# A change to a kernel

A Trainium2 kernel in raw Bass. Each change is traced through the code before it is run; then its result is given, and at the end why.

## The inputs

From the reference program:

~~~python
D_MODEL = 2048
BATCH = 1
SEQ = 256
DEPTH = 1
DEC_BATCH = 8
DEC_SEQ = 8
PAST_LEN = 2048
PAGE_SIZE = 128
HEAD_DIM = 128
POOL_WINDOWS = (2, 4, 8, 16)
N_POOL_GROUPS = len(POOL_WINDOWS)
POOL_WIDTH = D_MODEL // 4
POOL_GROUP_DIM = POOL_WIDTH // N_POOL_GROUPS
POOL_HIST = max(POOL_WINDOWS) - 1
CONV_WIDTH = 3 * D_MODEL // 8
N_CONV_HEADS = CONV_WIDTH // HEAD_DIM
SHORT_CONV = 3
SGU_WIDTH = 3 * D_MODEL // 8
N_SGU_HEADS = SGU_WIDTH // HEAD_DIM
SGU_HEAD_DIM = HEAD_DIM
CHUNK = 128
MIX_WIDTH = POOL_WIDTH + CONV_WIDTH + SGU_WIDTH
IN_WIDTH = POOL_WIDTH + 3 * CONV_WIDTH + 2 * SGU_WIDTH
D_FF = 11 * D_MODEL // 4
FFN_CONV = 3
EPS = 1e-6
kernel_name = "hybrid_pool_shortconv_chunkgmlp_decoder_step"
_drawn_inputs = setup_inputs
def setup_inputs(seed: int = 0) -> dict:
    key = jax.random.key(seed)
    ks = jax.random.split(key, 24)
    f32 = jnp.float32
    nrm = lambda k, shape, scale: (jax.random.normal(k, shape, f32) * scale)
    gain = lambda k, shape: 1.0 + 0.05 * jax.random.normal(k, shape, f32)
    return {
        "x_prompt": nrm(ks[0], (BATCH, SEQ, D_MODEL), 1.0),
        "x_sample": nrm(ks[1], (DEC_BATCH, DEC_SEQ, D_MODEL), 1.0),
        "state_pool": nrm(ks[2], (DEPTH, DEC_BATCH, POOL_HIST, POOL_WIDTH), 1.0),
        "state_conv": nrm(ks[3], (DEPTH, DEC_BATCH, SHORT_CONV - 1, CONV_WIDTH), 1.0),
        "state_ffn": nrm(ks[4], (DEPTH, DEC_BATCH, FFN_CONV - 1, D_FF), 1.0),
        "g_mix_pre": gain(ks[5], (DEPTH, D_MODEL)),
        "g_mix_post": gain(ks[6], (DEPTH, D_MODEL)),
        "g_ffn_pre": gain(ks[7], (DEPTH, D_MODEL)),
        "g_ffn_post": gain(ks[8], (DEPTH, D_MODEL)),
        "w_in": nrm(ks[9], (DEPTH, D_MODEL, IN_WIDTH), D_MODEL ** -0.5),
        "pool_w": nrm(ks[10], (DEPTH, N_POOL_GROUPS, POOL_GROUP_DIM, POOL_GROUP_DIM), POOL_GROUP_DIM ** -0.5),
        "pool_scale": gain(ks[11], (DEPTH, POOL_WIDTH)),
        "conv_w": nrm(ks[12], (DEPTH, SHORT_CONV, CONV_WIDTH), SHORT_CONV ** -0.5),
        "sgu_norm": gain(ks[13], (DEPTH, SGU_WIDTH)),
        "sgu_w": nrm(ks[14], (DEPTH, N_SGU_HEADS, CHUNK, CHUNK), CHUNK ** -0.5),
        "sgu_b": gain(ks[15], (DEPTH, N_SGU_HEADS, CHUNK)),
        "w_out": nrm(ks[16], (DEPTH, MIX_WIDTH, D_MODEL), MIX_WIDTH ** -0.5),
        "ffn_up": nrm(ks[17], (DEPTH, D_MODEL, 2 * D_FF), D_MODEL ** -0.5),
        "ffn_conv_w": nrm(ks[18], (DEPTH, FFN_CONV, D_FF), FFN_CONV ** -0.5),
        "ffn_conv_b": nrm(ks[19], (DEPTH, D_FF), 0.02),
        "ffn_down": nrm(ks[20], (DEPTH, D_FF, D_MODEL), D_FF ** -0.5),
    }
def setup_inputs(seed=0):
    import zlib
    import numpy as np
    out = dict(_drawn_inputs(seed))
    spreads = {}
    factors = {'pool_scale': 3.035, 'ffn_conv_b': 4.976, 'sgu_b': 2.771}
    for name, (base, spread) in spreads.items():
        noise = np.random.default_rng([zlib.crc32(name.encode()), seed]).standard_normal(out[name].shape)
        drawn = base * np.exp(spread * noise) if base else spread * noise
        out[name] = __import__('jax').numpy.asarray(drawn.astype(out[name].dtype))
    for name, factor in factors.items():
        out[name] = (out[name] * factor).astype(out[name].dtype)
    return out
~~~

## The kernel

This version passes the check below. Parts that the changes do not touch are left out, as marked.

~~~python
from contextlib import ExitStack
import concourse.bass as bass
from concourse import mybir
F32 = mybir.dt.float32
F32R = mybir.dt.float32r
ACT = mybir.ActivationFunctionType
ALU = mybir.AluOpType
P = 128
EPS = 1e-6
WINDOWS = (2, 4, 8, 16)
def hybrid_layer(nc, x_prompt, x_sample, state_pool, state_conv, state_ffn, g_mix_pre, g_mix_post,
                 g_ffn_pre, g_ffn_post, w_in, pool_w, pool_scale, conv_w, sgu_norm, sgu_w, sgu_b,
                 w_out, ffn_up, ffn_conv_w, ffn_conv_b, ffn_down,
                 y_prompt, y_sample, new_pool_prompt, new_pool_sample, new_conv_prompt,
                 new_conv_sample, new_ffn_prompt, new_ffn_sample, new_chunk_v):
    SEQ, D = x_prompt.shape[1:]
    NB, TB = x_sample.shape[:2]
    TS = NB * TB
    T = SEQ + TS
    KD = D // P
    NPOOL = len(WINDOWS)
    NCONV = conv_w.shape[2] // P
    NSGU = sgu_norm.shape[1] // P
    NF = ffn_conv_b.shape[1] // P
    PH = state_pool.shape[2]
    CH = state_conv.shape[2]
    GROUPS = 4
    NG = NF // GROUPS
    TT = [(0, P), (P, P), (2 * P, TS)]
# ... lines 30 to 34 left out
    M_CONV, M_SGU = NPOOL, NPOOL + NCONV
    READY = [0, M_SGU, M_SGU + 1, 1, M_SGU + 2, M_SGU + 3, 2, M_SGU + 4, M_SGU + 5, 3] + \
            [M_CONV + j for j in range(NCONV)]
    C_V = NSGU
    C_POOL = 2 * NSGU
    C_CONV = C_POOL + NPOOL
    C_OUT = C_CONV + 3 * NCONV
    C_FFN = C_OUT + KD
    PER_GROUP = 2 * NG + KD
    QD = D // 512
    WIDE = KD - 4
    PIECES = [(0, 4), (4, NG - 8), (NG - 4, 4)]
    TILES = (2, 0, 1)
    LP = PH + SEQ
    WP = PH + TB
    ZP = LP + NB * WP
    LC = CH + SEQ
    WC = CH + TB
    ZC = LC + NB * WC
    YC = ZC - CH
    CHUNK_B, TILE_B = KD * P * 4, T * 4
    at = {}
    top = [(nc.sbuf_base + 31) // 32 * 32]
    def region(name, size):
        at[name] = top[0]
        top[0] += (size + 31) // 32 * 32
# ... lines 61 to 73 left out
    def sb(name, shape, dt=F32, where=None, plus=0):
        return nc.alloc_sbuf_tensor_at(name, shape, dt, offset=at[where or name] + plus)
# ... lines 76 to 85 left out
    ones = sb("ones", [P, P])
# ... lines 87 to 89 left out
    acc = sb("acc", [P, T])
    sq = sb("sq", [P, T])
# ... lines 92 to 125 left out
    HW = T + TS
# ... lines 127 to 131 left out
    y_tok = sb("y_tok", [P, 3, D], where="a_hi")
    f_tok = [sb(f"f_tok{n}", [P, 512], where="a_hi" if n < 8 else "m_lo",
                plus=24576 + 2048 * n if n < 8 else NG * TILE_B) for n in range(3 * (QD - 1))]
# ... lines 135 to 153 left out
    X_PARTS = [(0, 2), (2, 2), (4, 2), (6, 2), (8, 4), (12, 4)]
    BY_ACT = 2
    W_AFTER = (0, 2, 4, 6, 8, 12)
    X_PART = [n for n, (k0, nk) in enumerate(X_PARTS) for _ in range(nk)]
    with ExitStack() as ctx:
        def sem(name):
            return ctx.enter_context(nc.semaphore(name))
        mm = [ctx.enter_context(nc.psum_tensor(f"mm{i}", [P, 512], F32)) for i in range(2)]
        tb = [ctx.enter_context(nc.psum_tensor(f"tb{i}", [P, 512], F32)) for i in range(6)]
# ... lines 163 to 200 left out
        squared = sem("squared")
# ... lines 202 to 206 left out
        dstep = sem("dstep")
# ... lines 208 to 225 left out
        f_gained = sem("f_gained")
        turned = sem("turned")
        x_blocks = sem("x_blocks")
        taken = sem("taken")
        rows_done = sem("rows_done")
        lows_out = sem("lows_out")
        s_full = sem("s_full")
        rest_done = sem("rest_done")
        gain_b_in = sem("gain_b_in")
        row_squared = sem("row_squared")
        y_done = sem("y_done")
        y_factors = sem("y_factors")
        v_stored = sem("v_stored")
        hist_stored = sem("hist_stored")
        stored = sem("stored")
        SUMMED = [1, 2, 1 + KD, 2 + KD, 1 + KD + WIDE]
        UNITS = sorted([((6, 6, 7, 9, 10, 11)[3 * k4 + i], "f", k4, i) for k4 in range(QD - 2)
                        for i in range(3)] +
                       [(8, "state", n, 0) for n in range(2)])
        UNITS += [(WIDE, "f", QD - 2, i) for i in range(3)]
        BLOCKS = [(i, b, a) for i, (t0, nt) in enumerate(TT) for b in range(nt // 32) for a in range(P // 32)]
        PER_CHUNK = 4
        assert len(BLOCKS) <= PER_CHUNK * (WIDE - 2)
        Y_ORDER = [(k4, TILES[x]) for x in range(3) for k4 in range(QD)]
        def tile(t, k, n=1):
            return t[:, k * T:(k + n) * T] if type(k) is int else t[:, bass.ds(k * T, n * T)]
        EARLY = 2
        def copied(k):
            return x_copied[k % 2], k // 2 + 1
        def h_tile(i, lo, hi):
            flat = h_hi[:, :, :].rearrange("p k c -> p (k c)")
            return flat[:, i * HW + lo:i * HW + hi] if type(i) is int else \
                flat[:, bass.ds(i * HW + lo, hi - lo)]
        def col(k):
            return vec[:, k:k + 1] if type(k) is int else vec[:, bass.ds(k, 1)]
        def samples(t, start, width, lo, hi):
            return t[:, start:start + NB * width].rearrange("p (b w) -> p b w", b=NB)[:, :, lo:hi]
        V_MIX_PRE, V_MIX_POST, V_FFN_PRE, V_FFN_POST = 0, KD, 2 * KD, 3 * KD
        V_CONV = 4 * KD
        V_SGU = V_CONV + 3 * NCONV
        V_POOL = V_SGU + NSGU
        V_FCONV = V_POOL + NPOOL
        V_FBIAS = V_FCONV + 3 * NF
# ... lines 269 to 286 left out
        def stage(q):
            yield q.dma_start(pool_raw[:, :, :], state_pool[0].rearrange("b r (g c) -> (b r) g c", c=P))
            yield q.dma_start(conv_raw[:, :], state_conv[0].rearrange("b r (j c) -> j (b r) c", c=P))
            yield q.dma_start(sgu_raw[:, :, :], sgu_w[0].rearrange("h q s -> q h s"))
            sf = state_ffn[0].rearrange("b r (j c) -> j (b r) c", c=P)
            for n in range(6):
                m = min(8, NF - 8 * n)
                yield q.dma_start(ffn_raw[0:16 * m, n, :], sf[8 * n:8 * n + m])
            yield q.dma_start(pool_w_sb[:, :, :], pool_w[0].rearrange("g c d -> c g d"))
            yield q.dma_start(sgu_bias[:, :, :],
                              sgu_b.rearrange("a h q -> a (h q)").to_broadcast([P, NSGU * P]))
        N_VECS, N_STAGED = 6 + 3, 3 + 6 + 2
        win_v = w_in[0].rearrange("(k p) n -> p k n", p=P)
        def load_w(q, n):
            k0, nk = X_PARTS[n]
            q.dma_start(raw[:, 2 * k0 * P:2 * (k0 + nk) * P].rearrange("p (k c) -> p k c", c=2 * P),
                         win_v[:, k0:k0 + nk, U0 * P:(U0 + 2) * P]).then_inc(w_in_part[n], 16)
        block = ctx.enter_context(nc.Block())
        @block.sync
        def _(sp):
# ... lines 307 to 309 left out
            def wcols(view, b):
                return view[:, :, b * P:(b + 1) * P] if type(b) is int else view[:, :, bass.ds(b * P, P)]
            def load(q, e, src, blocks=KD, width=P, first=False):
                if not first:
                    sp.wait_ge(w_hi_done, 4 * q + 2 * e - 3)
                off = (q % 2) * (2 * KD * P) + e * KD * P
                dst = raw[:, off:off + blocks * P] if type(q) is int else \
                    raw[:, bass.ds(off, blocks * P)]
                sp.dma_start(dst.rearrange("p (k c) -> p k c", c=width), src).then_inc(landed[e], 16)
            xp = x_prompt[0].rearrange("(t p) d -> p t d", p=P)
            def load_x(n):
                k0, nk = X_PARTS[n]
                cs = slice(k0 * P, (k0 + nk) * P)
                sp.dma_start(x_tok[:, 0:2, cs], xp[:, :, cs]).then_inc(x_in[n], 16)
                sp.dma_start(x_tok[0:TS, 2, cs],
                             x_sample.rearrange("b t d -> (b t) d")[:, cs]).then_inc(x_in[n], 16)
            for n in range(len(X_PARTS)):
                load_x(n)
# ... lines 328 to 350 left out
            def store_states():
                sp.wait_ge(states_done, 1)
                sp.dma_start(new_pool_prompt[0, 0].rearrange("r (g c) -> g r c", c=P),
                             state_out[0:NPOOL * PH, 0, :]).then_inc(stored, 16)
                for g in range(NPOOL):
                    sp.dma_start(new_pool_sample[0, :, PH - TB:PH, g * P:(g + 1) * P],
                                 state_out[(g % 2) * TS:(g % 2 + 1) * TS, 1 + g // 2, :]).then_inc(stored, 16)
                sp.dma_start(new_conv_prompt[0, 0].rearrange("r (j c) -> j r c", c=P),
                             state_out[0:NCONV * CH, 3, :]).then_inc(stored, 16)
                sp.dma_start(new_conv_sample[0].rearrange("b r (j c) -> j (b r) c", c=P),
                             state_out[0:NCONV * NB * CH, 4, :]).then_inc(stored, 16)
            n_stored = NPOOL + 3
            for c in range(6):
                sp.wait_ge(w_lo_done, 2 * (C_FFN - 4 + c) + 2)
                sp.wait_ge(w_hi_done, 2 * (C_FFN - 2 + c) + 1)
                off = ((C_FFN + c) % 4) * KD * P
                sp.dma_start(raw[:, off:off + KD * P].rearrange("p (k c) -> p k c", c=P),
# ... lines 368 to 370 left out
            def load_group(g, n_pairs, i0=0):
                with sp.Fori(i0, NG) as i:
                    q = C_FFN // 2 + g * (PER_GROUP // 2) + i
                    load(q, 0, wcols(up, g * NG + i))
                    load(q, 1, wcols(up, NF + g * NG + i))
                with sp.Fori(0, n_pairs) as i:
                    q = C_FFN // 2 + g * (PER_GROUP // 2) + NG + i
                    for e in range(2):
                        rows = down[:, g * NG:(g + 1) * NG] if type(g) is int else \
                            down[:, bass.ds(g * NG, NG)]
                        load(q, e, rows[:, :, bass.ds((2 * i + e) * P, P)], NG)
            load_group(0, KD // 2, 3)
            with sp.Fori(1, GROUPS - 1) as g:
                load_group(g, KD // 2)
            load_group(GROUPS - 1, WIDE // 2)
            for j, (k0, nk) in enumerate(PIECES):
                k0 += (GROUPS - 1) * NG
                load(q_end + j // 2, j % 2, down[:, k0:k0 + nk, WIDE * P:D], 4 * nk, 512)
            sp.wait_ge(w_lo_done, 4 * q_end)
            sp.dma_start(gain[:, :], g_ffn_post[:, WIDE * P:D].to_broadcast([P, 512])).then_inc(gain_b_in, 16)
            sp.wait_ge(taken, 1 + max(n for n, u in enumerate(UNITS) if u[1] == "state"))
            sp.dma_start(new_ffn_prompt[0, 0].rearrange("r (j c) -> j r c", c=P),
                         ffn_out[0:NF * CH, 0, :]).then_inc(stored, 16)
            nf = new_ffn_sample[0].rearrange("b r (j c) -> j (b r) c", c=P)
            for n in range(6):
                m = min(8, NF - 8 * n)
                sp.dma_start(nf[8 * n:8 * n + m], ffn_out[0:16 * m, 1 + n, :]).then_inc(stored, 16)
            n_stored += 7
            for n, (k4, i) in enumerate(Y_ORDER):
                t0, nt = TT[i]
                cs = slice(k4 * 512, (k4 + 1) * 512)
                sp.wait_ge(y_done, n + 1)
                dst = y_prompt[0, t0:t0 + P, cs] if i < 2 else \
                    y_sample.rearrange("b t d -> (b t) d")[:, cs]
                sp.dma_start(dst, y_tok[0:nt, i, cs]).then_inc(stored, 16)
                n_stored += 1
            sp.wait_ge(stored, 16 * n_stored)
        @block.tensor
        def _(pe):
            def passes(out, e, k, hi, lo, start, stop, ready_hi=None, ready_lo=None, w=None):
                o = (e * KD + k) * P if w is None else (2 * k + e) * P if w == "both" else k * P
                s = slice(o, o + P)
                whi, wlo = (w_hi, w_lo) if w in (None, "both") else w
                hi = h_tile(k, 0, T) if hi is h_hi else tile(hi, k)
                if ready_hi:
                    pe.wait_ge(*ready_hi)
                pe.matmul(out, whi[:, s], hi, start=start, stop=False)
                pe.matmul(out, wlo[:, s], hi, start=False, stop=False)
                if ready_lo:
                    pe.wait_ge(*ready_lo)
                return pe.matmul(out, whi[:, s], tile(lo, k), start=False, stop=stop)
            def chunk(q, e, hi, lo, order, ready_hi=None, ready_lo=None, beside=None, bank=None,
                      hurry=False, w=None):
                pe.wait_ge(w_lo_done, 4 * q + 2 * e + 2 - hurry)
                if bank is None and (type(q) is not int or q >= 1):
                    pe.wait_ge(drained[e], q)
                out = (bank or mm[e])[:, 0:T]
                for n, k in enumerate(order):
                    if hurry and n == KD // 2:
                        pe.wait_ge(w_lo_done, 4 * q + 2 * e + 2)
                    for small in (beside or {}).get(n, ()):
                        small()
                    last = passes(out, e, k, hi, lo, n == 0, n == len(order) - 1,
                                  ready_hi and ready_hi(n), ready_lo and ready_lo(n), w)
                last.then_inc(used, 1)
            def pair(q, hi, lo, order, ready_hi=None, ready_lo=None):
                for e in range(2):
                    chunk(q, e, hi, lo, order, ready_hi, ready_lo)
            def token_sums(n):
                pe.wait_ge(summed, SUMMED[n])
                if n:
                    pe.wait_ge(r_done, n - (n > 2))
                if n == 3:
                    pe.wait_ge(f_scaled, KD)
                tiles = TT if n == 4 else [(0, P), (P, P), (T - P, P)]
                bank = mm[1] if n == 4 else tb[5]
                parts = [acc, sq] if n == 4 else [acc]
                if n == 4:
                    pe.wait_ge(squared, 2 * KD + WIDE)
                for i, (t0, nt) in enumerate(tiles):
                    for part in parts:
                        last = pe.matmul(bank[0:nt, i:i + 1], part[:, t0:t0 + nt], ones[:, 0:1],
                                         start=(part is acc), stop=(part is parts[-1]))
                last.then_inc(total, 1)
            def out_sums(part):
                if part is acc:
                    pe.wait_ge(summed, SUMMED[2])
                    pe.wait_ge(r_done, 2)
                else:
                    pe.wait_ge(squared, KD)
                for i, t0 in enumerate((0, P, T - P)):
                    last = pe.matmul(tb[5][:, i:i + 1], part[:, t0:t0 + P], ones[:, 0:1],
                                     start=(part is acc and i == 0), stop=(part is sq and i == 2))
                if part is sq:
                    last.then_inc(total, 1)
            def stay_warm(n):
                for _ in range(n):
                    pe.matmul(tb[4][:, 0:T], w_hi[:, 0:P], w_hi[:, 0:T], start=True, stop=True)
            def spread_r(n):
                pe.wait_ge(diag_done, n + 1)
                pe.matmul(tb[5][:, 64:64 + P], ones[:, :], diag[:, 0, :], start=True, stop=True)
                pe.matmul(tb[5][:, 64 + P:64 + SEQ], ones[:, :], diag[:, 1, :], start=True, stop=True)
                pe.matmul(tb[5][:, 64 + SEQ:64 + T], ones[:, :], diag[:, 2, P - TS:P],
                          start=True, stop=True).then_inc(spread, 1)
            def keep_warm(n):
                for _ in range(n):
                    pe.matmul(tb[5][:, 0:T], warm[:, 0:P], warm[:, :], start=True, stop=True)
# ... lines 478 to 480 left out
            def turn_x(k):
                n = X_PART[k]
                if k == X_PARTS[n][0]:
                    pe.wait_ge(x_in[n], 32)
                if k >= 6:
                    pe.wait_ge(*copied(k - 6))
                if k == 0:
                    pe.wait_ge(x_padded, 1)
                for t0, nt in TT:
                    last = pe.transpose(tb[k % 6][:, t0:t0 + P], x_tok[:, t0 // P, k * P:(k + 1) * P],
                                        ident[:, :])
                last.then_inc(x_turned, 1)
# ... lines 493 to 495 left out
            AHEAD = 3
# ... lines 497 to 534 left out
            def corners():
                pe.wait_ge(tril_done, 1)
                pe.wait_ge(sel_done, 1)
                pe.matmul(tb[0][0:TS, 0:NSGU * TB], sel[:, :], ws[0:TB, :, 0:TB],
                          start=True, stop=True).then_inc(corner_mm, 1)
            chunk(1, 0, a_hi, a_lo, order)
            chunk(1, 1, a_hi, a_lo, order)
# ... lines 542 to 550 left out
            def pool_map(g):
                pe.wait_ge(pooled_done, g + 1)
                if g:
                    pe.wait_ge(m_lo_done, READY.index(g - 1) + 1)
                pe.matmul(tb[4][:, 0:T], pool_w_sb[:, g, :], pooled[:, :], start=True,
                          stop=True).then_inc(pool_mm, 1)
            def turn_v(j):
                if j >= 2:
                    pe.wait_ge(v_tok_done, j - 1)
                for i, (t0, n) in enumerate(TT):
                    last = pe.transpose(tb[j % 2][0:n, i * P:(i + 1) * P],
                                        f[:, (NSGU + j) * T + t0:(NSGU + j) * T + t0 + n], ident[:, :])
                last.then_inc(v_turned, 1)
            def gate_v(j):
                pe.wait_ge(v_tok_done, j + 1)
                if j >= 2:
                    pe.wait_ge(mix_ready, j - 1)
                out = tb[2 + j % 2]
                for i in range(2):
                    pe.matmul(out[:, i * P:(i + 1) * P], v_tok[:, j % 2, i * P:(i + 1) * P],
                              ws[:, j, :], start=True, stop=True)
                pe.matmul(out[:, SEQ:T], vs_tok[:, j * P:(j + 1) * P],
                          bd[:, j, :, :].rearrange("s b q -> s (b q)"), start=True,
                          stop=True).then_inc(sgu_mm, 1)
            def mixers(g):
                j = 2 * g
                return {1: [lambda: turn_v(j)], 2: [lambda: turn_v(j + 1)], 5: [lambda: pool_map(g)],
                        8: [lambda: gate_v(j)], 10: [lambda: gate_v(j + 1)]}
# ... lines 579 to 608 left out
            def up_pairs(g, i0):
                with pe.Fori(i0, NG) as i:
                    pair(C_FFN // 2 + g * (PER_GROUP // 2) + i, a_hi, a_lo, order)
            def ready_h(done, g):
                return lambda n: {0: (done, g * NG + NG - 1), NG - 1: (done, g * NG + NG)}.get(n)
            def down_pairs(g):
                with pe.Fori(0, KD // 2) as i:
                    pair(C_FFN // 2 + g * (PER_GROUP // 2) + NG + i, h_hi, m_lo, range(NG),
                         ready_h(h_hi_done, g), ready_h(h_lo_done, g))
# ... lines 618 to 642 left out
            def turn_unit(n):
# ... lines 644 to 656 left out
                else:
                    pe.wait_ge(f_gained, 4 * k4 + 4)
                    t0, nt = TT[i]
                    for k in range(4):
# ... lines 661 to 665 left out
            def seed_rows(i):
                t0 = TT[i][0]
                for j in range(4):
                    o = (WIDE + j) * T + t0
                    pe.matmul(row_bank[i][:, j * P:(j + 1) * P], f[:, o:o + P], ident[:, :],
                              start=(j == 0), stop=False, is_transpose=True)
            def add_samples():
                for j in range(4):
                    o = (WIDE + j) * T + SEQ
                    pe.matmul(mm[0][0:TS, j * P:(j + 1) * P], f[:, o:o + TS], ident[:, :],
                              start=False, stop=False)
# ... lines 677 to 708 left out
            for j in range(len(PIECES)):
                pe.wait_ge(w_lo_done, 4 * q_end + 2 * j + 2)
                last = rows(2, j)
                if j == 2:
                    last.then_inc(rows_done, 1)
                if j == 1:
                    add_samples()
                last = rows(0, j)
                if j == 2:
                    last.then_inc(rows_done, 1)
                if j == 0:
                    for n, u in enumerate(UNITS):
# ... lines 721 to 725 left out
            for j in range(len(PIECES)):
                last = rows(1, j)
            last.then_inc(rows_done, 1)
        @block.scalar
        def _(act):
# ... lines 731 to 734 left out
            def split_half(c, h, dst, base=0):
                off = (c % 4) * KD * P + h * (KD * P // 2)
                d = base + h * (KD * P // 2)
                act.wait_ge(landed[c % 2], 16 * (c // 2))
                act.activation(dst[:, d:d + KD * P // 2], raw[:, off:off + KD * P // 2],
                               ACT.Copy).then_inc(w_hi_done, 1)
            def split_hi(q, e, blocks=KD):
                act.wait_ge(landed[e], 16 * q)
                if type(q) is not int or q >= 1:
                    act.wait_ge(used, 2 * q + e - 1)
                off = (q % 2) * (2 * KD * P) + e * KD * P
                half = blocks * P // 2
                for h in range(2):
                    o = off + h * half
                    src = raw[:, o:o + half] if type(q) is int else raw[:, bass.ds(o, half)]
                    d = e * KD * P + h * half
                    act.activation(w_hi[:, d:d + half], src, ACT.Copy).then_inc(w_hi_done, 1)
            def root(n):
                act.wait_ge(meaned, n + 1)
                act.activation(cols[:, 1, 0:3], cols[:, 0, 0:3], ACT.Sqrt).then_inc(rooted, 1)
            def keep_r(n):
                act.wait_ge(spread, n + 1)
                dst = r_x if n == 0 else r_v
                act.activation(dst[:, :], tb[5][:, 64:64 + T], ACT.Copy).then_inc(r_done, 1)
            def split_part(n, done):
                k0, nk = X_PARTS[n]
                act.wait_ge(w_in_part[n], 16)
                o = slice(2 * k0 * P, 2 * (k0 + nk) * P)
                act.activation(w_hi[:, o], raw[:, o], ACT.Copy).then_inc(done, 1)
# ... lines 764 to 774 left out
            def keep_u(c, j, e):
                act.wait_ge(used, c + 1)
                act.activation(tile(uT, j), mm[e][:, 0:T], ACT.Copy).then_inc(drained[e], 1)
# ... lines 778 to 791 left out
            def pool_hi(g):
                act.wait_ge(pool_mm, g + 1)
                act.activation(tile(m_hi, g), tb[4][:, 0:T], ACT.Copy,
                               scale=col(V_POOL + g)).then_inc(m_hi_done, 1)
            def take_v(j):
                act.wait_ge(v_turned, j + 1)
                if j >= 2:
                    act.wait_ge(sgu_mm, j - 1)
                act.activation(v_tok[:, j % 2, :], tb[j % 2][:, 0:SEQ], ACT.Copy)
                act.activation(vs_tok[:, j * P:(j + 1) * P], tb[j % 2][0:TS, SEQ:SEQ + P],
                               ACT.Copy).then_inc(v_tok_done, 1)
            def sgu_hi(j):
                act.wait_ge(mix_ready, j + 1)
                act.activation(tile(m_hi, M_SGU + j), tile(vT, NSGU + j), ACT.Copy).then_inc(m_hi_done, 1)
# ... lines 806 to 825 left out
            def take_out(c, m, e):
                act.wait_ge(used, c + 1)
                act.wait_ge(summed, SUMMED[1] + m)
                act.activation(sq[:, :], mm[e][:, 0:T], ACT.Square).then_inc(squared, 1)
                act.activation(tile(f, m), mm[e][:, 0:T], ACT.Copy,
                               scale=col(V_MIX_POST + m)).then_inc(drained[e], 1)
# ... lines 832 to 859 left out
            act.wait_ge(used, C_FFN)
            act.wait_ge(summed, SUMMED[2])
            act.activation(sq[:, :], mm[1][:, 0:T], ACT.Square).then_inc(squared, 1)
            split_half(C_FFN + 2, 0, up_w[0][0])
            root(2)
# ... lines 865 to 867 left out
            for k in range(KD):
                act.wait_ge(x1_done, k + 1)
                act.activation(tile(a_hi, k), tile(xT, k), ACT.Copy,
                               scale=col(V_FFN_PRE + k)).then_inc(a_hi_done, 1)
                act.activation(tile(f, k), tile(xT, k), ACT.Square).then_inc(squared, 1)
                if k in (10, 13):
                    split_half(C_FFN + 3, (k - 10) // 3, up_w[1][0])
# ... lines 875 to 879 left out
            def up_step(g, i, n, early=False, blocks=KD):
                q = C_FFN // 2 + g * (PER_GROUP // 2) + i
                if early and i:
                    split_hi(C_FFN // 2 + EARLY + 1, i - 1)
                if not early:
                    split_hi(q + 1, 0, blocks)
                act.wait_ge(conv_done, n + 1)
                act.activation(gel[:, 0:SEQ], yf[:, 0:SEQ], ACT.Gelu_apprx_tanh, bias=col(V_FBIAS + n))
                act.activation(gel[:, SEQ:T].rearrange("p (b t) -> p b t", b=NB),
                               samples(yf, LC, WC, 0, TB), ACT.Gelu_apprx_tanh,
                               bias=col(V_FBIAS + n)).then_inc(gelu_done, 1)
                act.wait_ge(h_ready, n + 1)
                act.activation(h_tile(i, 0, T), val[:, :], ACT.Copy).then_inc(h_hi_done, 1)
                if not early:
                    split_hi(q + 1, 1, blocks)
            def up_steps(g, i0=0):
                with act.Fori(i0, NG - 1) as i:
                    up_step(g, i, g * NG + i)
                up_step(g, NG - 1, g * NG + NG - 1, blocks=NG)
            def group(g, last):
# ... lines 900 to 907 left out
                def take_unit(n):
# ... lines 909 to 911 left out
                    if what == "f":
                        act.activation(f_tok[3 * k4 + i][0:nt, :], bank[0:nt, :], ACT.Copy).then_inc(taken, 1)
                    elif k4 == 0:
                        act.activation(ffn_out[0:NF * CH, 0, :], bank[0:NF * CH, 0:P], ACT.Copy)
                        act.activation(ffn_out[:, 1:4, :].rearrange("p a c -> p (a c)"),
                                       bank[:, P:4 * P], ACT.Copy).then_inc(taken, 1)
                    else:
                        act.activation(ffn_out[:, 4:6, :].rearrange("p a c -> p (a c)"),
# ... lines 920 to 922 left out
                def split_wide(j):
                    act.wait_ge(landed[j % 2], 16 * (q_end + j // 2))
                    if j == 1:
                        act.wait_ge(x_blocks, len(BLOCKS))
                    else:
                        act.wait_ge(used, 2 * q_end - 1 + j // 2)
                    dst, base = ((w_hi, 0), (wx_hi, 0), (w_hi, KD * P))[j]
                    off = ((q_end + j // 2) % 2) * (2 * KD * P) + (j % 2) * KD * P
                    half = PIECES[j][1] * 256
                    for h in range(2):
                        act.activation(dst[:, base + h * half:base + (h + 1) * half],
                                       raw[:, off + h * half:off + (h + 1) * half],
                                       ACT.Copy).then_inc(w_hi_done, 1)
                act.preload_act_table(ACT.Sqrt)
                for m in range(WIDE):
# ... lines 938 to 945 left out
                    act.wait_ge(drained[m % 2], qd + m // 2 + 1)
                    act.wait_ge(summed, SUMMED[3] + m)
                    act.activation(sq[:, :], tile(f, m), ACT.Square).then_inc(squared, 1)
                    act.wait_ge(squared, 2 * KD + m + 1)
                    act.activation(tile(f, m), tile(f, m), ACT.Copy,
                                   scale=col(V_FFN_POST + m)).then_inc(f_gained, 1)
# ... lines 952 to 956 left out
            def square_rows(x):
                i = TILES[x]
                nt = TT[i][1]
                if i == 2:
                    act.wait_ge(s_full, 1)
                    rows = f_tok[11][0:TS, :]
                else:
                    act.wait_ge(rows_done, x + 1)
                    rows = tb[4 + i][:, :]
                act.activation(junk[0:nt, :], rows, ACT.Square,
                               accum_out=ssq[0:nt, i:i + 1]).then_inc(row_squared, 1)
                act.wait_ge(row_squared, x + 1)
                act.wait_ge(rest_done, 1)
                act.activation(cols[0:nt, 1, i:i + 1], ssq[0:nt, i:i + 1], ACT.Sqrt, scale=1.0 / D,
                               bias=rest[0:nt, i:i + 1]).then_inc(rooted, 1)
            def copy_lows():
                act.wait_ge(rows_done, 1)
                act.activation(s_low[:, :], mm[0][TS:P, :], ACT.Copy).then_inc(lows_out, 1)
            for i in range(EARLY + 1):
                up_step(0, i, i, early=True)
            up_steps(0, EARLY + 1)
            group(0, False)
            with act.Fori(1, GROUPS - 1) as g:
                up_steps(g)
                group(g, False)
            up_steps(GROUPS - 1)
            group(GROUPS - 1, True)
            act.wait_ge(gain_b_in, 16)
            copy_lows()
            for x in range(3):
                square_rows(x)
        @block.vector
        def _(dve):
            def split_half(c, h, hi, lo, base=0):
                off = (c % 4) * KD * P + h * (KD * P // 2)
                d = slice(base + h * (KD * P // 2), base + (h + 1) * (KD * P // 2))
                dve.wait_ge(w_hi_done, 2 * c + h + 1)
                dve.tensor_tensor(lo[:, d], raw[:, off:off + KD * P // 2], hi[:, d].bitcast(F32),
                                  ALU.subtract).then_inc(w_lo_done, 1)
            def split_lo(q, e, blocks=KD):
                off = (q % 2) * (2 * KD * P) + e * KD * P
                half = blocks * P // 2
                for h in range(2):
                    dve.wait_ge(w_hi_done, 4 * q + 2 * e + h + 1)
                    o = off + h * half
                    src = raw[:, o:o + half] if type(q) is int else raw[:, bass.ds(o, half)]
                    d = slice(e * KD * P + h * half, e * KD * P + (h + 1) * half)
                    dve.tensor_tensor(w_lo[:, d], src, w_hi[:, d].bitcast(F32),
                                      ALU.subtract).then_inc(w_lo_done, 1)
            steps = [0]
            def step(ins):
                steps[0] += 1
                ins.then_inc(dstep, 1)
                dve.wait_ge(dstep, steps[0])
# ... lines 1011 to 1032 left out
            def split_part(n, hi_done, done):
                k0, nk = X_PARTS[n]
                dve.wait_ge(hi_done, n - 1 if n >= 2 else n + 1)
                o = slice(2 * k0 * P, 2 * (k0 + nk) * P)
                dve.tensor_tensor(w_lo[:, o], raw[:, o], w_hi[:, o].bitcast(F32), ALU.subtract).then_inc(done, 1)
# ... lines 1038 to 1074 left out
            def fill_zz(g, c, e):
                dve.wait_ge(used, c + 1)
                if g:
                    dve.wait_ge(zz_free, g)
                dve.tensor_copy(samples(zz, LP, WP, 0, PH), pool_hist[:, g, :, :])
                dve.tensor_tensor(zz[:, PH:LP], mp[e], r_x[:, 0:SEQ], ALU.mult)
                dve.tensor_tensor(samples(zz, LP, WP, PH, WP), ms[e],
                                  r_x[:, SEQ:T].rearrange("p (b t) -> p b t", b=NB),
                                  ALU.mult).then_inc(drained[e], 1)
                dve.wait_ge(drained[e], c // 2 + 1)
# ... lines 1085 to 1104 left out
            def pool_lo(g):
                dve.wait_ge(m_hi_done, READY.index(g) + 1)
                dve.scalar_tensor_tensor(out=tile(m_lo, g), in0=tb[4][:, 0:T], scalar=col(V_POOL + g),
                                         in1=tile(m_hi, g).bitcast(F32), op0=ALU.mult,
                                         op1=ALU.subtract).then_inc(m_lo_done, 1)
# ... lines 1110 to 1123 left out
            def gate_lo(j):
                dve.wait_ge(m_hi_done, READY.index(M_SGU + j) + 1)
                dve.tensor_tensor(tile(m_lo, M_SGU + j), tile(f, NSGU + j),
                                  tile(m_hi, M_SGU + j).bitcast(F32), ALU.subtract).then_inc(m_lo_done, 1)
# ... lines 1128 to 1157 left out
                    def head_step(ins):
                        made[0] += 1
                        ins.then_inc(dstep, 1)
                        dve.wait_ge(dstep, made[0] + 2 * PER_HEAD * i)
# ... lines 1162 to 1204 left out
            def add_out_square(m):
                dve.wait_ge(squared, m + 1)
                dve.wait_ge(summed, SUMMED[1] + m)
                dve.tensor_tensor(acc[:, :], acc[:, :], sq[:, :], ALU.add).then_inc(summed, 1)
            add_out_square(0)
            add_out_square(1)
# ... lines 1211 to 1230 left out
            def scale_out(k):
                dve.tensor_tensor(tile(f, k), tile(f, k), tb[5][:, 64:64 + T],
                                  ALU.mult).then_inc(f_scaled, 1)
            def add_x(k):
                dve.wait_ge(f_scaled, k + 1)
                dve.tensor_tensor(tile(xT, k), tile(xT, k), tile(f, k), ALU.add).then_inc(x1_done, 1)
            def x1_lo(k):
                dve.wait_ge(a_hi_done, KD + k + 1)
                dve.scalar_tensor_tensor(out=tile(a_lo, k), in0=tile(xT, k), scalar=col(V_FFN_PRE + k),
                                         in1=tile(a_hi, k).bitcast(F32), op0=ALU.mult,
                                         op1=ALU.subtract).then_inc(a_lo_done, 1)
            AHEAD = 3
# ... lines 1243 to 1251 left out
            def fold(n):
                return dve.tensor_tensor(tile(f, 0, n), tile(f, 0, n), tile(f, n, n), ALU.add)
            q0 = C_FFN // 2
            dve.wait_ge(spread, 3)
            for h in range(2):
                split_half(C_FFN + 3, h, *up_w[1])
            dve.wait_ge(squared, 2 * KD)
            step(fold(KD // 2))
            for h in range(2):
                split_half(C_FFN + 4, h, w_hi, w_lo)
            step(fold(KD // 4))
            step(fold(KD // 8))
            dve.tensor_tensor(acc[:, :], tile(f, 0), tile(f, 1), ALU.add).then_inc(summed, 1)
            stats(3, D)
            for h in range(2):
# ... lines 1267 to 1270 left out
            def up_step(g, i, n, early=False, blocks=KD):
                q = C_FFN // 2 + g * (PER_GROUP // 2) + i
                gate_mm, val_mm = (tb[0:4] + [tb[4], mm[1]])[2 * i:2 * i + 2] if early else mm
                dve.wait_ge(used, 2 * q + 1)
                dve.wait_ge(zf_free, n + 1)
                dve.tensor_copy(samples(zf, LC, WC, 0, CH),
                                ffn_hist[:, bass.ds(n * (NB * CH), NB * CH)]
                                .rearrange("p (b r) -> p b r", b=NB))
                dve.tensor_tensor(zf[:, CH:LC], gate_mm[:, 0:SEQ], r_v[:, 0:SEQ], ALU.mult)
                dve.tensor_tensor(samples(zf, LC, WC, CH, WC),
                                  gate_mm[:, SEQ:T].rearrange("p (b t) -> p b t", b=NB),
                                  r_v[:, SEQ:T].rearrange("p (b t) -> p b t", b=NB),
                                  ALU.mult).then_inc(drained[0], 1)
                dve.wait_ge(drained[0], q + 1)
                dve.tensor_scalar(yf[:, 0:YC], zf[:, 0:YC], col(V_FCONV + n), None,
                                  ALU.mult).then_inc(dstep, 1)
                dve.wait_ge(dstep, block_base + PER_BLOCK * n + 1)
                dve.scalar_tensor_tensor(out=yf[:, 0:YC], in0=zf[:, 1:1 + YC], scalar=col(V_FCONV + NF + n),
                                         in1=yf[:, 0:YC], op0=ALU.mult, op1=ALU.add).then_inc(dstep, 1)
                dve.wait_ge(dstep, block_base + PER_BLOCK * n + 2)
                dve.scalar_tensor_tensor(out=yf[:, 0:YC], in0=zf[:, 2:2 + YC],
                                         scalar=col(V_FCONV + 2 * NF + n), in1=yf[:, 0:YC],
                                         op0=ALU.mult, op1=ALU.add).then_inc(conv_done, 1)
                if early and i:
                    split_lo(C_FFN // 2 + EARLY + 1, i - 1)
                if not early:
                    split_lo(q + 1, 0, blocks)
                dve.wait_ge(used, 2 * q + 2)
                dve.tensor_tensor(val[:, :], val_mm[:, 0:T], r_v[:, :], ALU.mult).then_inc(drained[1], 1)
                dve.wait_ge(drained[1], q + 1)
                dve.wait_ge(gelu_done, n + 1)
                dve.tensor_tensor(val[:, :], val[:, :], gel[:, :], ALU.mult).then_inc(h_ready, 1)
                dve.wait_ge(h_hi_done, n + 1)
                if type(g) is int and g == GROUPS - 1:
                    dve.tensor_tensor(h_tile(i, T, HW), val[:, SEQ:T], h_tile(i, SEQ, T).bitcast(F32),
                                      ALU.subtract)
                dve.tensor_tensor(tile(m_lo, i), val[:, :], h_tile(i, 0, T).bitcast(F32),
                                  ALU.subtract).then_inc(h_lo_done, 1)
                dve.wait_ge(h_lo_done, n + 1)
                if not early:
                    split_lo(q + 1, 1, blocks)
            def add_down(q, e, m):
                dve.wait_ge(used, 2 * q + e + 1)
                dve.tensor_tensor(tile(f, m), mm[e][:, 0:T], tile(f, m), ALU.add).then_inc(drained[e], 1)
            def up_steps(g, i0=0):
                with dve.Fori(i0, NG - 1) as i:
                    up_step(g, i, g * NG + i)
                up_step(g, NG - 1, g * NG + NG - 1, blocks=NG)
            def group(g, last):
                dve.wait_ge(f_zeroed, 1)
                qd = C_FFN // 2 + g * (PER_GROUP // 2) + NG
                if not last:
# ... lines 1323 to 1329 left out
                    return
                def add_square(m):
                    dve.wait_ge(squared, 2 * KD + m + 1)
                    dve.wait_ge(summed, SUMMED[3] + m)
                    dve.tensor_tensor(acc[:, :], acc[:, :], sq[:, :], ALU.add).then_inc(summed, 1)
                def split_wide(j):
                    dst, base = ((w_lo, 0), (wx_lo, 0), (w_lo, KD * P))[j]
                    his = (w_hi, wx_hi, w_hi)[j]
                    off = ((q_end + j // 2) % 2) * (2 * KD * P) + (j % 2) * KD * P
                    half = PIECES[j][1] * 256
                    for h in range(2):
                        dve.wait_ge(w_hi_done, 4 * q_end + 2 * j + h + 1)
                        d = slice(base + h * half, base + (h + 1) * half)
                        dve.tensor_tensor(dst[:, d], raw[:, off + h * half:off + (h + 1) * half],
                                          his[:, d].bitcast(F32), ALU.subtract).then_inc(w_lo_done, 1)
                dve.wait_ge(spread, 4)
                step(dve.memset(acc[:, :], 0.0))
                step(dve.memset(ssq[:, :], 0.0))
                def turn_block(i, b, a):
                    t0 = TT[i][0] + 32 * b
                    dve.transpose(
                        y_tok[32 * b:32 * b + 32, i, :].rearrange("p (k c) -> p k c", c=P)[:, :, 32 * a:32 * a + 32],
                        xT[32 * a:32 * a + 32, :].rearrange("p (k t) -> p k t", t=T)[:, :, t0:t0 + 32]
                        ).then_inc(x_blocks, 1)
                for m in range(WIDE):
                    add_down(qd + m // 2, m % 2, m)
                    if m:
                        add_square(m - 1)
                    if m < WIDE - 2:
                        split_lo(qd + m // 2 + 1, m % 2, NG)
                    else:
                        split_wide(m - WIDE + 2)
                    for block in BLOCKS[PER_CHUNK * m:PER_CHUNK * m + PER_CHUNK]:
                        turn_block(*block)
                split_wide(2)
            for i in range(EARLY + 1):
                up_step(0, i, i, early=True)
            up_steps(0, EARLY + 1)
            group(0, 0)
            with dve.Fori(1, GROUPS - 1) as g:
                up_steps(g)
                group(g, 0)
            up_steps(GROUPS - 1)
            steps[0] += PER_BLOCK * NF
            group(GROUPS - 1, 1)
            dve.wait_ge(total, 5)
            dve.tensor_scalar(rest[:, 0:3], mm[1][:, 0:3], 1.0 / D, EPS, ALU.mult,
                              ALU.add).then_inc(rest_done, 1)
            dve.wait_ge(rest_done, 1)
            def mean_of(x):
                i = TILES[x]
                nt = TT[i][1]
                dve.wait_ge(row_squared, x + 1)
                step(dve.scalar_tensor_tensor(out=cols[0:nt, 0, i:i + 1], in0=ssq[0:nt, i:i + 1],
                                              scalar=1.0 / D, in1=rest[0:nt, i:i + 1], op0=ALU.mult,
                                              op1=ALU.add))
            def factor_of(x):
                i = TILES[x]
                nt = TT[i][1]
                v, root, r, t = (cols[0:nt, y, i:i + 1] for y in range(4))
                dve.wait_ge(rooted, 5 + x)
                step(dve.reciprocal(r, root))
                step(dve.scalar_tensor_tensor(out=t, in0=r, scalar=-0.5, in1=r, op0=ALU.mult, op1=ALU.mult))
                step(dve.tensor_tensor(t, t, v, ALU.mult))
                dve.scalar_tensor_tensor(out=r, in0=t, scalar=1.5, in1=r, op0=ALU.add,
                                         op1=ALU.mult).then_inc(y_factors, 1)
                dve.wait_ge(y_factors, x + 1)
            def gain_rows(x):
                i = TILES[x]
                nt = TT[i][1]
                mine = f_tok[9 + i][0:nt, :]
                step(dve.tensor_tensor(mine, mine if i == 2 else tb[4 + i][:, :], gain[0:nt, :], ALU.mult))
            def leave(*pieces):
                for k4, i in pieces:
                    nt = TT[i][1]
                    piece = y_tok[0:nt, i, k4 * 512:(k4 + 1) * 512]
                    dve.scalar_tensor_tensor(out=piece, in0=f_tok[3 * k4 + i][0:nt, :],
                                             scalar=cols[0:nt, 2, i:i + 1],
                                             in1=piece, op0=ALU.mult, op1=ALU.add).then_inc(y_done, 1)
            dve.wait_ge(gain_b_in, 16)
            dve.wait_ge(lows_out, 1)
            dve.tensor_tensor(f_tok[11][0:TS, :], mm[0][0:TS, :], s_low[:, :], ALU.add).then_inc(s_full, 1)
            dve.wait_ge(taken, len(UNITS))
            mean_of(0)
            gain_rows(0)
            factor_of(0)
            mean_of(1)
            gain_rows(1)
            factor_of(1)
            leave(*Y_ORDER[0:2 * QD])
            mean_of(2)
            gain_rows(2)
            factor_of(2)
            leave(*Y_ORDER[2 * QD:])
        @block.gpsimd
        def _(pool):
            own = sem("own")
            steps = [0]
            def step(ins):
                steps[0] += 1
                ins.then_inc(own, 1)
                pool.wait_ge(own, steps[0])
            pool.dma_start(new_pool_sample[0, :, 0:PH - TB, :],
                           state_pool[0, :, TB:PH, :]).then_inc(hist_stored, 16)
            step(pool.memset(ident[:, :], 0.0))
            pool.memset(ones[:, :], 1.0)
            pool.affine_select(out=ident[:, :], in_=ident[:, :], compare_op=ALU.not_equal, fill=1.0,
                               base=0, pattern=[[-1, P]], channel_multiplier=1).then_inc(consts, 1)
            for g, w in enumerate(WINDOWS):
                pool.memset(icnt[:, g, w - 1:16], 1.0 / w)
                for t in range(w - 1):
                    pool.memset(icnt[:, g, t:t + 1], 1.0 / (t + 1))
            def add_square(src, first, last):
                dst = acc if first else sq
                ins = pool.tensor_tensor(dst[:, :], src, src, ALU.mult)
                step(ins)
                if not first:
                    ins = pool.tensor_tensor(acc[:, :], acc[:, :], sq[:, :], ALU.add)
                    if last:
                        ins.then_inc(summed, 1)
                    else:
                        step(ins)
# ... lines 1452 to 1494 left out
            for k in range(1, KD):
                pool.wait_ge(f_scaled, k + 1)
                pool.tensor_tensor(tile(xT, k), tile(xT, k), tile(f, k), ALU.add).then_inc(x1_done, 1)
            pool.wait_ge(summed, SUMMED[3])
            pool.memset(f[:, :], 0.0).then_inc(f_zeroed, 1)
            def save_zf(g, i, n):
                pool.wait_ge(drained[0], C_FFN // 2 + g * (PER_GROUP // 2) + i + 1)
                pool.tensor_copy(ffn_tail_p[:, bass.ds(n * CH, CH)], zf[:, LC - CH:LC])
                pool.tensor_copy(ffn_tail_s[:, bass.ds(n * (NB * CH), NB * CH)]
                                 .rearrange("p (b r) -> p b r", b=NB),
                                 samples(zf, LC, WC, WC - CH, WC)).then_inc(zf_free, 1)
# ... lines 1506 to 1509 left out
_INS = ['x_prompt', 'x_sample', 'state_pool', 'state_conv', 'state_ffn', 'g_mix_pre', 'g_mix_post',
        'g_ffn_pre', 'g_ffn_post', 'w_in', 'pool_w', 'pool_scale', 'conv_w', 'sgu_norm', 'sgu_w',
        'sgu_b', 'w_out', 'ffn_up', 'ffn_conv_w', 'ffn_conv_b', 'ffn_down']
def kernel(**inputs):
# ... lines 1514 to 1519 left out
    for name in _INS:
        a = _np.ascontiguousarray(inputs[name])
        arrays[f"in_{name}_dram"] = a
        args.append(nc.dram_tensor(f"in_{name}_dram", a.shape, _mybir.dt.from_np(a.dtype),
# ... lines 1524 to 1530 left out
    for i, shape in enumerate(outs):
        args.append(nc.dram_tensor(f"out_{i}_dram", tuple(shape), _mybir.dt.float32,
# ... lines 1533 to 1537 left out
~~~

## The check

Each version is built for the chip and then run in the instruction-level simulator with its race detector on. The run must end, and the outputs must be finite and agree with the reference within bounds. A version can fail by a data race, a semaphore race, a deadlock, NaN or inf, wrong values, a read of memory that it has not written, or a refusal by the build. The simulator fills memory that was never written with NaN and refuses most reads of bytes that still belong to an earlier tile.

## Change 1, to the kernel above

~~~diff
--- before.py
+++ after.py
@@ -238,7 +238,7 @@
         v_stored = sem("v_stored")
         hist_stored = sem("hist_stored")
         stored = sem("stored")
-        SUMMED = [1, 2, 1 + KD, 2 + KD, 1 + KD + WIDE]
+        SUMMED = [1, 2, 1 + KD, 2 + KD, 2 + KD + WIDE]
         UNITS = sorted([((6, 6, 7, 9, 10, 11)[3 * k4 + i], "f", k4, i) for k4 in range(QD - 2)
                         for i in range(3)] +
                        [(8, "state", n, 0) for n in range(2)])
@@ -398,13 +398,13 @@
             n_stored += 7
             for n, (k4, i) in enumerate(Y_ORDER):
                 t0, nt = TT[i]
-                cs = slice(k4 * 512, (k4 + 1) * 512)
+                cs = slice(k4 * 512, (k4 + 1) * 512 - (n == len(Y_ORDER) - 1) * 256)
                 sp.wait_ge(y_done, n + 1)
                 dst = y_prompt[0, t0:t0 + P, cs] if i < 2 else \
                     y_sample.rearrange("b t d -> (b t) d")[:, cs]
                 sp.dma_start(dst, y_tok[0:nt, i, cs]).then_inc(stored, 16)
                 n_stored += 1
-            sp.wait_ge(stored, 16 * n_stored)
+            sp.wait_ge(stored, 16 * (n_stored + 1))
         @block.tensor
         def _(pe):
             def passes(out, e, k, hi, lo, start, stop, ready_hi=None, ready_lo=None, w=None):
@@ -444,13 +444,9 @@
                     pe.wait_ge(f_scaled, KD)
                 tiles = TT if n == 4 else [(0, P), (P, P), (T - P, P)]
                 bank = mm[1] if n == 4 else tb[5]
-                parts = [acc, sq] if n == 4 else [acc]
-                if n == 4:
-                    pe.wait_ge(squared, 2 * KD + WIDE)
                 for i, (t0, nt) in enumerate(tiles):
-                    for part in parts:
-                        last = pe.matmul(bank[0:nt, i:i + 1], part[:, t0:t0 + nt], ones[:, 0:1],
-                                         start=(part is acc), stop=(part is parts[-1]))
+                    last = pe.matmul(bank[0:nt, i:i + 1], acc[:, t0:t0 + nt], ones[:, 0:1],
+                                     start=True, stop=True)
                 last.then_inc(total, 1)
             def out_sums(part):
                 if part is acc:
@@ -985,6 +981,11 @@
             copy_lows()
             for x in range(3):
                 square_rows(x)
+            k4, i = Y_ORDER[-1]
+            t0, nt = TT[i]
+            act.wait_ge(y_done, len(Y_ORDER) + 1)
+            act.dma_start(y_prompt[0, t0:t0 + nt, (k4 + 1) * 512 - 256:(k4 + 1) * 512],
+                          y_tok[0:nt, i, (k4 + 1) * 512 - 256:(k4 + 1) * 512]).then_inc(stored, 16)
         @block.vector
         def _(dve):
             def split_half(c, h, hi, lo, base=0):
@@ -1362,6 +1363,7 @@
                     for block in BLOCKS[PER_CHUNK * m:PER_CHUNK * m + PER_CHUNK]:
                         turn_block(*block)
                 split_wide(2)
+                add_square(WIDE - 1)
             for i in range(EARLY + 1):
                 up_step(0, i, i, early=True)
             up_steps(0, EARLY + 1)
@@ -1398,12 +1400,14 @@
                 i = TILES[x]
                 nt = TT[i][1]
                 mine = f_tok[9 + i][0:nt, :]
+                if i < 2:
+                    dve.wait_ge(rows_done, x + 1)
                 step(dve.tensor_tensor(mine, mine if i == 2 else tb[4 + i][:, :], gain[0:nt, :], ALU.mult))
-            def leave(*pieces):
+            def leave(*pieces, cs=slice(0, 512)):
                 for k4, i in pieces:
                     nt = TT[i][1]
-                    piece = y_tok[0:nt, i, k4 * 512:(k4 + 1) * 512]
-                    dve.scalar_tensor_tensor(out=piece, in0=f_tok[3 * k4 + i][0:nt, :],
+                    piece = y_tok[0:nt, i, k4 * 512 + cs.start:k4 * 512 + cs.stop]
+                    dve.scalar_tensor_tensor(out=piece, in0=f_tok[3 * k4 + i][0:nt, cs],
                                              scalar=cols[0:nt, 2, i:i + 1],
                                              in1=piece, op0=ALU.mult, op1=ALU.add).then_inc(y_done, 1)
             dve.wait_ge(gain_b_in, 16)
@@ -1413,14 +1417,16 @@
             mean_of(0)
             gain_rows(0)
             factor_of(0)
+            gain_rows(1)
             mean_of(1)
-            gain_rows(1)
             factor_of(1)
             leave(*Y_ORDER[0:2 * QD])
+            gain_rows(2)
             mean_of(2)
-            gain_rows(2)
             factor_of(2)
-            leave(*Y_ORDER[2 * QD:])
+            leave(*Y_ORDER[2 * QD:-1])
+            for h in range(2):
+                leave(Y_ORDER[-1], cs=slice(h * 256, (h + 1) * 256))
         @block.gpsimd
         def _(pool):
             own = sem("own")
~~~

### Trace

1. The diff, hunk by hunk.
   - `SUMMED[4]` changes. With KD=16 and WIDE=12 the list is [1, 2, 17, 18, 29] before and [1, 2, 17, 18, 30] after.
   - SP: the last y store loses 256 columns, and the final `stored` wait rises by 16.
   - PE `token_sums`: the `sq` matmuls and the wait on `squared` go. Banks are mm[1] or tb[5].
   - ACT: a new DMA of y_prompt columns after `y_done` 13.
   - DVE: `add_square(WIDE - 1)` after `split_wide(2)`.
   - DVE `gain_rows`: a wait on `rows_done` for i < 2. `leave` gets a column slice.
   - DVE tail: `gain_rows(1)` and `gain_rows(2)` move in front of `mean_of(1)` and `mean_of(2)`. The last piece is split in two.

2. Does `summed` reach 30? `stats(3, D)` follows the increment to 18. In the last group, `if m: add_square(m - 1)` runs for m=1..11, so squares 0..10 are added: 18+11=29. The new `add_square(11)` waits `squared` >= 32+12=44 and `summed` >= 18+11=29, then increments to 30. On ACT, m=0 squares under `summed` >= 18, m=5 under 23 and m=11 under 29, giving `squared` 33 to 44. The counts meet the constant.

3. Is acc complete, and can sq be overwritten too early? `add_square(11)` waits on 29, so the preceding acc write has completed. It waits on 44, so ACT's sq write has landed. No printed ACT square into sq follows m=11. The acc matmul now sums all twelve squares, where previously acc held eleven and sq the twelfth. The value is the same up to rounding.

4. PE loses `pe.wait_ge(squared, 2 * KD + WIDE)`. What did that wait cover? It covered the read of sq, which is gone. mm[1] was last read by `add_down` for m=11. ACT waits `drained[m % 2]` for that read before it squares, DVE waits on the square, and PE waits `summed` 30. The bank is free when PE writes it. Each `start=True, stop=True` matmul writes a separate column, with nothing to accumulate. The Trainium skill's PSUM page says that `first_mm` clears bits and not data, so columns 0..2 survive one another.

5. Can the later position of `summed` 30 close a cycle? DVE reaches it after `split_wide(2)`, which needs `w_hi_done` up to 4·q_end+6 from ACT. ACT's third piece needs `used` >= 2·q_end, supplied by the last ordinary chunks, and the landed weights. The call to `token_sums(4)` is in omitted lines. The printed lines show no cycle, so none is assumed.

6. The split of the last piece. `Y_ORDER` has 12 entries and the last is (3, 1). DVE increments `y_done` to 8, then for entries 8, 9 and 10 to 11, then 12 for columns 1536:1792 and 13 for 1792:2048. SP at n=0 waits 1, at n=6 waits 7 and at n=11 waits 12. It then moves `slice(1536, 1792)`. ACT waits 13 and moves `(k4 + 1) * 512 - 256` = 1792 to 2048 of rows 128:256. The halves are disjoint and together complete. `f_tok[10][0:nt, cs]` uses 0:256 and 256:512, matching the y_tok halves.

7. Does sharing `stored` between the SP and ACT queues give an ambiguous wait? The printed wait is at the full total, `16 * (n_stored + 1)`. The ACT DMA adds the one extra 16. All increments are needed to meet it, so a partial increment from either DMA cannot let it through. ACT may issue a plain DMA from SBUF to DRAM. Before `y_done` 13, DVE needs only `rooted` 7, which ACT supplies in `square_rows(2)` ahead of its new wait. No cycle appears there.

8. The moved `gain_rows`. For x=0, i=2: it still follows `mean_of(0)`, which waits `row_squared` 1. The in-place write of f_tok[11] therefore follows ACT's read of it. For x=1, i=0: the source is `tb[4 + i][:, :]`, tb[4], after `rows_done` 2. For x=2, i=1: the source is tb[5], after `rows_done` 3. PE has finished the rows in both cases, so the data is ready. The destinations f_tok[9] and f_tok[10] are read later by DVE after `step`, which waits for completion.

9. Does anything else touch tb[4] then? ACT in `square_rows(1)` waits `act.wait_ge(rows_done, x + 1)`, that is 2, then reads `rows = tb[4 + i][:, :]`, the same bank and all four quadrants. Before the change, DVE waited `row_squared` 2 inside `mean_of(1)` ahead of its read, so ACT's read had finished. After the change DVE's nearest waits are `rooted` 5 (in `factor_of(0)`) and `rows_done` 2. `rooted` 5 comes from `square_rows(0)`, which precedes ACT's tb[4] read. Nothing orders the two reads of tb[4].

10. Are two reads harmless? The Trainium skill's PSUM page says no: any two different engines on one bank and quadrant at once raise a collision, ScalarE read against VectorE read included, and colliding readers mostly get wrong data. A wait must therefore separate them. None does.

11. Would they meet in time? ACT finishes the root for x=0, and if `rows_done` is already 2 it starts a 512-column square. By the skill's ScalarE figures that takes roughly 186 + 0.83·512, about 610 ns, plus the cost of reading the accumulator. DVE, released by the same `rooted` 5, performs four dependent one-column steps and then starts `gain_rows(1)`. If each costs on the order of 100 ns, DVE's 512-column read of tb[4] begins before ACT has finished. If `rows_done` 2 arrives late instead, both engines are released together. Either way overlap is likely.

12. Same question for x=2. Eight `leave` operations precede `gain_rows(2)`, so ACT may already be past tb[5]. If `rows_done` 3 comes after those operations, both engines start on tb[5] together. The only waits are again the two on `rows_done` 3, and `row_squared` 3 is waited on only afterwards in `mean_of(2)`. This is a second unordered pair.

13. Does the printed code elsewhere leave such a pair? `pool_lo` waits `m_hi_done` after ACT's read of tb[4]. The DVE sum over mm[0] waits `lows_out`. `out_sums` and `token_sums` wait `r_done` before writing columns 0..2 of tb[5], although `keep_r` reads only columns from 64. That last case orders by bank and not by address, so the passing code treats the bank as the unit.

14. Weighing. The added square, the counts, the split store and the final wait all hold in the printed lines. What remains is ACT and DVE reading tb[4], then tb[5], with no order between them once `row_squared` no longer stands in front. Both sides are reads, so a detector that looks only for a write would let it through and the values would agree. One that follows the bank rule would stop at tb[4], the first pair met. The expected failure is a PSUM bank conflict at `gain_rows(1)`, with that doubt kept.

Verdict before the run: it fails with a data race (chance of passing: 42 in 100).

### Result

The version failed with a data race.

~~~text
PsumBankConflict: PSUM bank conflict (core 0): DVE READ(tb4) and the earlier Activation READ(tb4) both use PSUM bank 6, partitions 0-31, and nothing orders them: the earlier instruction is Activation instruction #713 and engine DVE is only synchronized with Activation instructions through #712.
Prior Instruction I-5236 : ACT Activation wait:S[rows_done]>=2 out=[dt.float32@junk_115_set:[[512, 128], [1, 512]], dt.float32@ssq_120_set:[[4, 128], [1, 1]]] in=[dt.float32@tb4_set:[[512, 128], [1, 512]], 0, 1, 0] func=ActivationFunctionType.Square  update:S[row_squared]++1
Current Instruction I-7179 : DVE TensorTensor wait:S[rows_done]>=2 out=[dt.float32@f_last0_117_set:[[512, 128], [1, 512]]] in=[dt.float32@tb4_set:[[512, 128], [1, 512]], dt.float32@gain_114_set:[[512, 128], [1, 512]]] op=AluOpType.mult  update:S[dstep]++1
~~~

## Trying a fix

Step 9 found it: instruction #713 is `square_rows(1)` reading `tb[4]` in bank 6, and `rooted` 5 orders DVE only through #712. The new `rows_done` wait is too weak; `row_squared` counts ACT's read and implies `rows_done`. The same line mends step 12's `tb[5]` pair.

~~~diff
--- before.py
+++ after.py
@@ -1402,5 +1402,5 @@
                 mine = f_tok[9 + i][0:nt, :]
                 if i < 2:
-                    dve.wait_ge(rows_done, x + 1)
+                    dve.wait_ge(row_squared, x + 1)
                 step(dve.tensor_tensor(mine, mine if i == 2 else tb[4 + i][:, :], gain[0:nt, :], ALU.mult))
             def leave(*pieces, cs=slice(0, 512)):
~~~

`row_squared` 2 and 3 come from ACT's squares of `tb[4]` and `tb[5]`, each after its own `rows_done` wait, so both bank pairs become ordered. ACT reaches them needing only `rows_done`, `s_full` and `rest_done`, all independent of the new wait, so no cycle appears. No count changes. The remaining risk is a fault in the left-out calls around `token_sums(4)`, or one in the split store; the trace found neither. Chance of passing: 92 in 100.

The patched version passed the check.

The run confirms that `row_squared` orders both reads, `tb[4]` and `tb[5]`, and that no other fault the check reports remains; the patched version was not run on a chip. The patch cures the fault. It gives up the overlap of DVE's product with ACT's square, and leaves the wait in `mean_of` already met for x=1 and 2. The forecast's "needing only" is false: ACT also waits `act.wait_ge(gain_b_in, 16)` and its own `row_squared`.

## Why change 1 failed

The rule comes from the message and from the Trainium skill's PSUM page: accesses by two engines to one bank and quadrant must be ordered, reads against reads included. Before the change, `row_squared` inside `mean_of(1)` and `mean_of(2)` kept DVE's reads behind ACT's. By that page, reads that overlap on a chip raise `PSUM_COLLISION`, and colliding readers mostly get wrong data. No chip run shows it here (not run).

The trace in hindsight. The trace's forecast was right. Steps 9 and 10 decided it and hold. Step 11's "on the order of 100 ns" for each DVE step is a guess that the finding did not need. Step 7's "DVE needs only `rooted` 7" is false: DVE also waits on `row_squared` 3, `lows_out` and `taken`, among others; ACT supplies those three ahead of its new wait too, so no cycle follows. Step 5 leaned on omitted lines for the place of `token_sums(4)`, and step 8 on `rows`, whose definition is not printed. The result settles the doubt in step 14 whether a read against a read is reported. Step 12's second pair, on tb[5], was not reached in the failing run; in the patched version the wait on `row_squared` 3 inside `gain_rows(2)` orders it.

To carry over. When a PSUM read moves ahead of another call on the same engine, list the waits inside that call: one that looks meant for a small statistic may be all that keeps a second engine's read of the same bank apart, and a wait on the producing matmul does not replace it.
